# A change to a kernel

A Trainium2 kernel in raw Bass. Each change is traced through the code before it is run; then its result is given, and at the end why.

## The inputs

From the reference program:

~~~python
D_MODEL = 1024
BATCH = 1
SEQ = 512
DEPTH = 1
N_META = 16
GRID_W = 64
NA_WIN_ROWS = 8
NA_WIN_COLS = 16
NA_HEADS = 8
NA_HEAD_DIM = 64
NA_WIDTH = NA_HEADS * NA_HEAD_DIM
GLA_HEADS = 4
GLA_DK = 64
GLA_DV = 128
GLA_KW = GLA_HEADS * GLA_DK
GLA_VW = GLA_HEADS * GLA_DV
GLA_GATE_RANK = 16
GLA_GATE_TAU = 16.0
GLA_CHUNK = 64
MIX_WIDTH = NA_WIDTH + GLA_VW
IN_COLS = 3 * NA_WIDTH + 2 * GLA_KW + 2 * GLA_VW + 2 * GLA_GATE_RANK
D_FF = 2816
CONV_W = 3
RMS_EPS = 1e-6
N_HEADS = 8
HEAD_DIM = 64
ATTN_WIDTH = N_HEADS * HEAD_DIM
IDX_HEADS = 8
IDX_DIM = 64
TOPK_MAX = 256
Q_BLOCK = 128
CONV_CH = 512
CONV_WIDTH = 31
D_FF_2 = -(-8 * D_MODEL // (3 * 256)) * 256
N_MOD = 6
EPS = 1e-6
_drawn_inputs = setup_inputs
def setup_inputs(seed=0):
    out = dict(first_inputs(seed))
    for name, value in second_inputs(seed + 1).items():
        if name != "x":
            out[name + "_2"] = value
    return out
def setup_inputs(seed=0):
    import zlib
    import numpy as np
    out = dict(_drawn_inputs(seed))
    spreads = {}
    factors = {'ffn_conv_b': 3.201,
     'norm_mix_g_2': 8.0,
     'b_dw_2': 23.913,
     'conv_ln_g_2': 37.753,
     'conv_ln_b_2': 39.032,
     'norm_ffn_g_2': 8.0,
     'b_ada_2': 4.335,
     'norm_final_g_2': 7.697}
    for name, (base, spread) in spreads.items():
        noise = np.random.default_rng([zlib.crc32(name.encode()), seed]).standard_normal(out[name].shape)
        drawn = base * np.exp(spread * noise) if base else spread * noise
        out[name] = __import__('jax').numpy.asarray(drawn.astype(out[name].dtype))
    for name, factor in factors.items():
        out[name] = (out[name] * factor).astype(out[name].dtype)
    return out
~~~

## The kernel

This version passes the check below. Parts that the changes do not touch are left out, as marked.

~~~python
import numpy as np
import concourse.bass as bass
from concourse import mybir
from contextlib import ExitStack
F32 = mybir.dt.float32
F32R = mybir.dt.float32r
I32 = mybir.dt.int32
ALU = mybir.AluOpType
ACT = mybir.ActivationFunctionType
AX = mybir.AxisListType
P = 128
D = 1024
KD = D // P
SEQ = 512
META = 16
T = META + SEQ
EPS = 1e-6
GRID_W, GRID_R = 64, 8
NA_H, DH = 8, 64
GLA_H, DK, DV, CHUNK = 4, 64, 128, 64
# ... lines 21 to 23 left out
JF = DFF // P
# ... lines 25 to 28 left out
FT = T - FT0
# ... lines 30 to 34 left out
ADA_EARLY = 40
# ... lines 36 to 53 left out
NUNIT = _at
T0 = {}
_at = 0
for _n, _w in UNITS:
    T0[_n] = _at
# ... lines 59 to 66 left out
def na_places(a):
    c0, W = na_window(a)
    body, meta = (META, 0) if a < 2 else (0, 8 * W)
    bias = (0, 272, 288, 688)[a]
# ... lines 71 to 94 left out
def build(nc, wstream, ada, hT, vecs, consts, masks, scanm, bias, up, out):
    ctx = ExitStack()
    with ctx:
        def sb(name, shape, at, dt=F32):
            return nc.alloc_sbuf_tensor_at(name, shape, dt, offset=at)
# ... lines 100 to 107 left out
        uhi = sb("uhi", [P, KD, T], at, F32R); at += KD * T * 4
        ulo = sb("ulo", [P, KD, T], at, F32R); at += KD * T * 4
# ... lines 110 to 114 left out
        ones = sb("ones", [P, P], at); at += 512
        small = sb("small", [P, 160], at); at += 640
        A0 = -(-at // 64) * 64
        def arena(offset):
            return A0 + offset
# ... lines 120 to 136 left out
        kendT = sb("kendT", [P, 5, 512], arena(o))
        vglT = sb("vglT", [P, 4, T], arena(o)); o += 10240
        vgl = sb("vgl", [P, 5, 512], arena(o))
# ... lines 140 to 146 stand in the diff
        kend = sb("kend", [P, 4, T], arena(o))
        oT = sb("oT", [P, 4, T], arena(o)); o += 8448
# ... lines 149 to 158 left out
        kgl = sb("kgl", [P, 2, T], arena(o)); o += 4224
        tx = sb("tx", [P, 4, T], arena(0)); o += 4224
# ... lines 161 to 167 stand in the diff
        gmask = sb("gmask", [P, 2, P], arena(o), I32); o += 1024
        S = sb("S", [P, 2, NCHUNK, 2, DV], arena(GATES))
# ... lines 170 to 178 left out
        FB = 90112
# ... lines 180 to 190 left out
        ada_acc = [sb(f"ada_acc{i}", [P, 1024], arena(FB + 4096 * i)) for i in range(5)]
# ... lines 192 to 232 left out
        G = ctx.enter_context(nc.psum_tensor("G", [P, 2, 2, 512], F32))
        B4 = ctx.enter_context(nc.psum_tensor("B4", [P, 4, 512], F32))
        def norm_halves(W):
            return (1, W) if W <= 512 else (2, W // 2)
        ROWS4 = [(0, META + SEQ // 2), (META + SEQ // 2, SEQ // 2)]
        NORMS = {"mix_pre": (0, T), "mix_post": (1, FT), "ffn_pre": (2, FT), "ffn_post": (3, SEQ),
                 "mix2": (4, SEQ), "ffn2": (5, SEQ), "final": (6, SEQ)}
        ADDED = ("mix_pre", "mix_post", "ffn_post", "ffn2", "final")
        HALVED = ("mix_post", "ffn_post", "ffn2", "final")
        HW = SEQ // 2
        HALF_SQUARED = {"mix_post": 2, "ffn_post": 6, "ffn2": 11, "final": 14}
        MIX2_ROOT = 9
        EARLY = 3
# ... lines 246 to 251 stand in the diff
            return {"mix_pre": (sq1, None, rstd1), "ffn_post": (sq3, ub3, rstd3),
                    "mix2": (sq4, ub4, rstd4), "ffn_pre": (sq2, None, rstdf)}.get(norm, (sq2, ub2, rstd2))
        def square_depth(norm):
            return 3 if norm == "mix_pre" else 2
        block = ctx.enter_context(nc.Block())
        @block.sync
        def _(sp):
# ... lines 259 to 274 left out
            sp.dma_start(ones[:, :], consts[:, P:2 * P]).then_inc(s["ones_in"], 16)
            sp.wait_ge(s["h_in1"], 32)
            load_unit(2)
            sp.dma_start(upt[:, :], up).then_inc(s["up_in"], 16)
# ... lines 279 to 283 left out
            for hp in range(2):
                sp.dma_start(biasn[:, hp, :, :], bias[:, hp, :, :]).then_inc(s[f"bias_in{hp}"], 16)
            def load_ada(x):
                i = x % ADA_RING
                if x >= ADA_RING:
                    sp.wait_ge(s["ada_used"], x - ADA_RING + 1)
# ... lines 290 to 292 left out
            def load_late(k):
                if k >= 2:
                    sp.wait_ge(s["ada_used"], ADA_EARLY + k - 1)
# ... lines 296 to 315 left out
        def _(pool):
            pool.memset(warm[:, :], 1.0).then_inc(s["warm_in"], 1)
            pool.wait_ge(s["unit_split"], 2)
            for n in range(2, NUNIT):
                i = n % RING
                pool.wait_ge(s["unit_hi"], n + 1)
                pool.tensor_tensor(wlo[:, i, :], raw[:, i, :], whi[:, i, :].bitcast(F32), ALU.subtract)\
                    .then_inc(s["unit_split"], 1)
        @block.tensor
        def _(pe):
# ... lines 326 to 352 stand in the diff
                else:
                    pe.wait_ge(s["sq_done"], KD * (r + 1))
                pe.matmul(B4[:, half, 0:hw], ones[:, :], sq[:, (KD - 1) % square_depth(norm), cols], start=False, stop=True)\
                    .then_inc(s["ss_ps"], 1)
            def sum_step(norm, k):
                r, W = NORMS[norm]
                nh, hw = norm_halves(W)
                pe.wait_ge(s["sq_done"], KD * r + k + 1)
# ... lines 361 to 363 left out
                last.then_inc(s["sq_used"], 1)
            def split_ready(group, k):
                pe.wait_ge(s["ulo_done"], SPLITS[group] + k + 1)
            def unit_ready(n):
                pe.wait_ge(s["unit_split"], n + 1)
            def residual_free(name, c):
                if c >= 2:
                    pe.wait_ge(s["h_done"], KD * (2 if name == "out2" else 3) + c - 1)
                else:
                    tile_free(T0[name] + c)
            def tile_free(t, at_least=2):
                pe.wait_ge(s["evac_done"], t - 1)
            def product(dst, slot, blocks, hi, lo, off, W, first=True, last=True, ready=None, halves=None):
                nh, hw = norm_halves(W)
# ... lines 378 to 388 left out
            def fm_tile(n, t, off=0, W=T, halves=None, order=range(KD)):
                unit_ready(n)
                if t >= 2:
                    tile_free(t)
# ... lines 393 to 405 stand in the diff
                            last.then_inc(s["unit_used"], 1)
            pe.wait_ge(s["warm_in"], 1)
# ... lines 408 to 420 left out
            def half_tile(dst, n, half):
                unit_ready(n)
                ins = product(dst, n % RING, [(k, k) for k in range(4 * half, 4 * half + 4)], uhi, ulo, 0, T,
                              first=(half == 0), last=(half == 1))
                if half == 1:
                    ins.then_inc(s["unit_used"], 1)
# ... lines 427 to 451 stand in the diff
            pe.wait_ge(s["evac_done"], T0["q_gl"] + 1)
            half_tile(G[:, 1], U0["k_gl"] + 1, 0)
            gate_logits(3)
            half_tile(G[:, 1], U0["k_gl"] + 1, 1)
# ... lines 456 to 460 left out
            def piece(x):
                i, r = x // 4, x % 4
# ... lines 463 to 469 stand in the diff
                    ins.then_inc(s["unit_used"], 1)
            for i in range(4):
                unit_ready(U0["v_gl"] + i)
                pe.wait_ge(s["evac_done"], T0["k_gl"] + 1 + i)
                product(G[:, i % 2], (U0["v_gl"] + i) % RING, [(k, k) for k in range(KD)], uhi, ulo, 0, T)\
# ... lines 475 to 479 left out
            pe.wait_ge(s["evac_done"], T0["v_gl"] + 4)
# ... lines 481 to 567 left out
            def na_scores(st):
                hp, a = st // 4, st % 4
                c0, W = na_window(a)
# ... lines 571 to 581 left out
            def na_transposes(st):
                c0, W, body, meta, _bias = na_places(st % 4)
# ... lines 584 to 597 left out
            def na_values(st):
                hp, a = st // 4, st % 4
                c0, W = na_window(a)
# ... lines 601 to 703 left out
            n, t, hw = U0["w_o"] + 7, T0["w_o"] + 7, FT // 2
# ... lines 705 to 725 left out
            def ffn_out(name, before_tile):
                before = 0 if name == "ffn_out" else JF
                def part_ready(k):
                    pe.wait_ge(s["ylow_done"], before + k + 1)
                for c in range(KD - 1):
                    t = T0[name] + c
                    for x in range(3):
# ... lines 733 to 737 left out
                        product(G[:, t % 2], n % RING, [(k - BLK * x, k) for k in ks], yhi, ylo, 0, SEQ,
                                first=(x == 0), last=(x == 2), ready=(lambda i: part_ready(BLK * x + i)) if c == 0 else None).then_inc(s["unit_used"], 1)
# ... lines 740 to 760 left out
                        last.then_inc(s["tile_half"], 1)
                sum_half(norm, 1)
# ... lines 763 to 771 stand in the diff
                r = NORMS["mix2"][0]
                for k in range(KD):
                    if half == 0:
                        pe.wait_ge(s["sqh_done"], k + 1)
# ... lines 776 to 785 stand in the diff
                fm_tile(U0["u2"] + i, T0["u2"] + i, 0, SEQ)
                if i == 3:
                    mod_part(4, ada_acc[4])
# ... lines 789 to 810 left out
            for e in range(24):
# ... lines 812 to 825 left out
                if e == 7:
                    pe.wait_ge(s["ln_added"], 3)
                    pe.matmul(G[:, 1, 1, :], ones[:, :], lnt[:, 0, :], start=True, stop=True).then_inc(s["ln_ps"], 1)
# ... lines 829 to 906 left out
            for i in range(8):
                n, hi, lo = U0["proj2"] + i, (ch, ah)[i % 2], (cl, al)[i % 2]
                unit_ready(n)
                if i == 0:
                    pe.wait_ge(s["cl_done"], 4)
                    pe.wait_ge(s["evac_done"], T0["proj2"])
# ... lines 913 to 915 left out
                for ct in range(2):
                    t = T0["proj2"] + 2 * i + ct
                    pe.wait_ge(s["evac_done"], t - 3)
# ... lines 919 to 921 left out
            pe.wait_ge(s["evac_done"], T0["out2"])
            two_tiles(U0["out2"], T0["out2"], lambda k: pe.wait_ge(s["ml_done"], k + 1), mh, ml, W=SEQ)
            for i in range(2, 8):
# ... lines 925 to 929 left out
                else:
                    product(G[:, t % 2, 0:1], n % RING, [(k, k) for k in range(KD)], mh, ml, 0, HW).then_inc(s["tile_half"], 1)
# ... lines 932 to 940 left out
        def _(act):
            rounded = [0]
            def hi_through(n):
                while rounded[0] <= min(n, NUNIT - 1):
                    m = rounded[0]
                    act.wait_ge(s[f"unit_in{m % RING}"], 16 * (m // RING) + 16)
                    act.activation(whi[:, m % RING, :], raw[:, m % RING, :], ACT.Copy).then_inc(s["unit_hi"], 1)
                    rounded[0] += 1
            def ln_and_exp():
                nc.scalar.preload_act_table_set("natural_log_exp_and_others")
            def square(norm, k, src):
                r, W = NORMS[norm]
# ... lines 953 to 959 stand in the diff
            def root(norm):
                r, W = NORMS[norm]
                nh, hw = norm_halves(W)
                rstd = scratch(norm)[2]
                if norm in ADDED:
                    act.wait_ge(s["ss_ps"], ADDED.index(norm) + 1)
                else:
                    act.wait_ge(s["sq_used"], KD * (unadded(norm) + 1))
                act.activation(rstd[:, 0:W].rearrange("p (x w) -> p x w", x=nh), B4[:, 0:nh, 0:hw], ACT.Ln,
                               bias=v("eps"), scale=1.0 / D).then_inc(s["ln_done"], 1)
                act.wait_ge(s["ln_done"], r + 1)
                act.activation(rstd[:, 0:W], rstd[:, 0:W], ACT.Exp, scale=-0.5).then_inc(s["rstd_done"], 1)
# ... lines 972 to 978 stand in the diff
            def root_half(norm, half, dst=None):
                r, W = NORMS[norm]
                hw = W // 2
                rstd = scratch(norm)[2][:, hw * half:hw * half + hw]
                act.wait_ge(s["ss_ps"], 2 * HALVED.index(norm) + half + 2)
                act.activation(rstd, B4[:, half, 0:hw], ACT.Ln, bias=v("eps"), scale=1.0 / D)\
                    .then_inc(s["half_step" if half == 0 else "ln_done"], 1)
                if half == 0:
                    act.wait_ge(s["half_step"], HALF_SQUARED[norm] + 1)
                else:
                    act.wait_ge(s["ln_done"], r + 1)
                act.activation(rstd if dst is None else dst, rstd, ACT.Exp, scale=-0.5)\
                    .then_inc(s["half_step" if half == 0 else "rstd_done"], 1)
            def high_step(norm, i):
# ... lines 993 to 999 stand in the diff
                act.wait_ge(s["sq_used"], KD + half + 1)
                act.activation(rstd, B4[:, half, 0:HW], ACT.Ln, bias=v("eps"), scale=1.0 / D)\
                    .then_inc(s["half_step" if half == 0 else "ln_done"], 1)
                if half == 0:
# ... lines 1004 to 1010 stand in the diff
                n, t = U0[name] + i, T0[name] + i
                nh, hw = norm_halves(W)
                tile_ready(n)
                act.activation(dst.rearrange("p (x w) -> p x w", x=nh), G[0:rows, t % 2, 0:nh, 0:hw], func, **kw)\
                    .then_inc(s["evac_done"], 1)
# ... lines 1016 to 1018 left out
            hi_through(0)
            for k in range(KD):
                act.wait_ge(s[f"h_in{k % 4}"], 16 * (k // 4) + 16)
                act.activation(uhi[:, k, :], h[:, k, :], ACT.Copy, scale=v("mix_pre", k)).then_inc(s["uhi_done"], 1)
# ... lines 1023 to 1040 stand in the diff
                act.activation(qdec[:, j, :], kend[:, j, :], ACT.Exp, scale=1.0 / 16).then_inc(s["gate_eb"], 1)
                act.activation(kinv[:, j, :], kend[:, j, :], ACT.Exp, scale=-1.0 / 16).then_inc(s["gate_eb"], 1)
                ends = (META - 1, META + CHUNK - 1) if j < 2 else (0, META)
                act.activation(dec[:, j, 0:1], kend[:, j, ends[0]:ends[0] + 1], ACT.Exp, scale=1.0 / 16)
                act.activation(dec[:, j, 1:NCHUNK], kend[:, j, ends[1]:ends[1] + CHUNK * (NCHUNK - 2) + 1:CHUNK], ACT.Exp,
                               scale=1.0 / 16)
                act.wait_ge(s["gate_b"], 2 * j + 2)
                act.activation(tx[:, j, :], tx[:, j, :], ACT.Exp, scale=1.0 / 16).then_inc(s["gate_ed"], 1)
# ... lines 1049 to 1062 left out
            def after_piece(x):
                if x % 4 == 3:
                    i = x // 4
                    hi_through(U0["mixed"] + i + RING - 1)
                    if i == 4:
                        act.wait_ge(s["evac_done"], T0["mixed"] + 4)
# ... lines 1069 to 1073 left out
            for i in range(5):
                n = P if i < 4 else META
                act.wait_ge(s["vgl_ps"], i + 1)
                act.activation(vgl[0:n, i, :], B4[0:n, i % 4, :], ACT.Copy).then_inc(s["vgl_done"], 1)
# ... lines 1078 to 1080 left out
            for i in range(5):
                n = P if i < 4 else META
                act.wait_ge(s["kend_ps"], i + 1)
                act.activation(kendT[0:n, i, :], B4[0:n, (i + 1) % 4, :], ACT.Copy).then_inc(s["kendT_done"], 1)
# ... lines 1085 to 1099 left out
            for hh in range(GLA_H):
                act.wait_ge(s["gss_ps"], hh + 1)
                bank = G[:, 1, :, 0:T // 2] if hh == 2 else B4[:, 2 * (hh % 3 % 2):2 * (hh % 3 % 2) + 2, 0:T // 2]
                act.activation(grs[:, hh, :].rearrange("p (x w) -> p x w", x=2), bank, ACT.Ln,
                               bias=v("eps"), scale=1.0 / DV).then_inc(s["gln_done"], 1)
# ... lines 1105 to 1108 left out
            def na_exp(st):
# ... lines 1110 to 1114 left out
                for par in range(2):
                    act.activation(sc[:, st % 3, par, 0:8 * W + META], sc[:, st % 3, par, 0:8 * W + META], ACT.Exp,
                                   bias=nmx[:, 2 * (st % 3) + par:2 * (st % 3) + par + 1],
# ... lines 1118 to 1179 left out
            act.activation(rstdn[:, :].rearrange("p (x w) -> p x w", x=2), B4[:, 0:2, 0:T // 2], ACT.Ln,
                           bias=v("eps"), scale=1.0 / 512).then_inc(s["na_ln"], 1)
# ... lines 1182 to 1300 left out
            for i in range(4):
                evac("q2", i, q2[:, i, :], W=SEQ)
                if i == 1:
                    act.wait_ge(s["wi2_ps"], 1)
                    act.activation(wi2[:, :, :], G[:, 0, 1, 0:32].rearrange("p (a n) -> p a n", a=4), ACT.Copy,
                                   scale=8 ** -0.5).then_inc(s["wi2_done"], 1)
# ... lines 1307 to 1365 left out
            for st in range(19):
# ... lines 1367 to 1375 left out
                if st >= 5 and st % 4 == 1:
# ... lines 1377 to 1380 left out
                    act.activation(rb[:, :], B4[:, 2 + (b + 1) % 2, :], ACT.Copy).then_inc(s["rb_done"], 1)
# ... lines 1382 to 1384 left out
            act.wait_ge(s["evac_done"], T0["gb2"] + 8)
            for half in sgb:
                act.activation(half[:, :, :], half[:, :, :], ACT.Sigmoid).then_inc(s["sgb_done"], 1)
            for i in range(4):
                for br in range(2):
# ... lines 1390 to 1393 left out
                    for ct in range(2):
                        t = T0["proj2"] + 4 * i + 2 * br + ct
                        act.activation(yab[:, 2 * br + ct, :], G[:, t % 2, (t // 2) % 2, :], ACT.Copy)\
                            .then_inc(s["evac_done"], 1)
                for ct in range(2):
                    c = 2 * i + ct
                    act.wait_ge(s["mrg_done"], c + 1)
                    act.activation(mh[:, c, :], yab[:, ct, :], ACT.Copy).then_inc(s["mh_done"], 1)
            def residual_tiles(name, per, norm):
                before = KD * (2 if name == "out2" else 3)
                ln_and_exp()
                for c in range(KD - 1):
                    hi_through(U0[name] + per * c + RING - 2 + per)
                    act.wait_ge(s["h_done"], before + c + 1)
                    square(norm, c, h[:, c, META:T])
                for half in range(2):
                    if half == 0:
                        act.wait_ge(s["h_half"], KD + HALVED.index(norm) - 1)
                    else:
                        act.wait_ge(s["h_done"], before + KD)
                    square_half(norm, half, h[:, KD - 1, META + HW * half:META + HW * half + HW])
                    if half == 0:
# ... lines 1416 to 1422 stand in the diff
            for i in range(2, len(STEPS)):
                high_step("ffn2", i)
# ... lines 1425 to 1432 left out
        def _(dve):
            step = [0]
            def link(ins):
                step[0] += 1
                ins.then_inc(s["dve_step"], 1)
# ... lines 1438 to 1458 stand in the diff
                    if i < len(STEPS):
                        norm_step(norm, i)
                    if i >= 1:
                        low_step(norm, i - 1)
                dve.wait_ge(s["ulo_done"], SPLITS[norm] + len(STEPS))
            def add_square(norm, k):
# ... lines 1465 to 1471 stand in the diff
                dve.tensor_tensor(acc[:, 0:W], sq[:, 0, 0:W] if k == 1 else acc[:, 0:W], sq[:, k % depth, 0:W], ALU.add)\
                   .then_inc(s["sq_added"], 1)
            def split_unit(n):
                dve.wait_ge(s["unit_hi"], n + 1)
                dve.tensor_tensor(wlo[:, n, :], raw[:, n, :], whi[:, n, :].bitcast(F32), ALU.subtract)\
                   .then_inc(s["unit_split"], 1)
            def first_low(k):
                dve.wait_ge(s["uhi_done"], k + 1)
                dve.scalar_tensor_tensor(ulo[:, k, :], h[:, k, :], v("mix_pre", k), uhi[:, k, :].bitcast(F32),
                                         ALU.mult, ALU.subtract).then_inc(s["ulo_done"], 1)
            dve.wait_ge(s["pre_in"], 16)
            split_unit(0)
            first_low(0)
# ... lines 1485 to 1492 stand in the diff
            def normed_qkv(name, i, dst, bank):
                dve.wait_ge(s["unit_used"], U0[name] + i + 1)
# ... lines 1495 to 1502 stand in the diff
                dve.wait_ge(s["gate_ps"], j + 1)
                dve.tensor_scalar(tx[:, j, :].rearrange("p (x w) -> p x w", x=2), B4[:, 2 * b:2 * b + 2, 0:T // 2],
                                  v("gate_bias", j), None, ALU.add).then_inc(s["gate_x"], 1)
            def gate_scan(j):
                b, fwd = j % 2, j < 2
# ... lines 1508 to 1517 stand in the diff
                dve.tensor_tensor(tx[:, j, META:T].rearrange("p (c n) -> p c n", n=CHUNK),
                                  body[:, :, e1:e1 + 1].broadcast_to([P, NCHUNK - 1, CHUNK]), body, ALU.subtract)
                dve.tensor_tensor(tx[:, j, 0:META], kend[:, j, e0:e0 + 1].broadcast_to([P, META]), kend[:, j, 0:META],
                                  ALU.subtract).then_inc(s["gate_b"], 1)
            def gate_out(j):
# ... lines 1523 to 1527 left out
                dve.tensor_tensor(kend[:, j, :], kgl[:, hp, :], tx[:, j, :], ALU.mult).then_inc(s["kend_done"], 1)
            dve.wait_ge(s["gla_in"], 16)
            dve.wait_ge(s["vec_in"], 16)
            gate_in(0)
# ... lines 1532 to 1552 stand in the diff
                dve.tensor_tensor(dst[:, 0:META], G[:, 0, 0, 0:META], rstd1[:, 0:META], ALU.mult)
                if MIXED[i][0] == "k":
                    dve.tensor_tensor(dst[:, T:T + META], G[:, 0, 0, 0:META], rstd1[:, 0:META], ALU.mult)
                dve.tensor_tensor(dst[:, META:T].rearrange("p (c x r) -> p x r c", x=2, r=4),
                                  both[:, :, 0:256].rearrange("p x (r c) -> p x r c", r=4),
                                  rstd1[:, META:T].rearrange("p (x r c) -> p x r c", x=2, r=4), ALU.mult).then_inc(s["evac_done"], 1)
# ... lines 1559 to 1612 left out
            def na_soft(st):
                hp, a = st // 4, st % 4
                c0, W, body, meta, first = na_places(a)
# ... lines 1616 to 1724 left out
                    dve.tensor_tensor(h[:, q, FT0:T], h[:, q, FT0:T], ub2[:, q % 2, 0:FT], ALU.add).then_inc(s["h_done"], 1)
# ... lines 1726 to 1772 left out
            def ada_step(x, block, acc):
                k = x % KD
                part = B4[:, 0:2, :].rearrange("p a b -> p (a b)") if x < ADA_EARLY else acc[:, :]
# ... lines 1776 to 1784 left out
            for k in range(1, KD):
                while x < ada_by(3 * k + 5):
                    part = x // KD
# ... lines 1788 to 1794 left out
            dve.scalar_tensor_tensor(gm2, mod[:, 8:16], 1.0, v("mix2", 0, 8), ALU.add, ALU.mult).then_inc(s["modv_done"], 1)
# ... lines 1796 to 1831 left out
                    dve.scalar_tensor_tensor(gf2, mod[:, 32:40], 1.0, v("ffn2", 0, 8), ALU.add, ALU.mult).then_inc(s["modv_done"], 1)
# ... lines 1833 to 1960 left out
            def add_residual(name, per, scale, norm):
                before = KD * (2 if name == "out2" else 3)
# ... lines 1963 to 1970 left out
                for half in range(2):
                    cols = slice(META + HW * half, META + HW * half + HW)
                    if half == 0:
                        dve.wait_ge(s["tile_half"], HALVED.index(norm) + 1)
# ... lines 1975 to 1978 left out
                    dve.scalar_tensor_tensor(h[:, c, cols], G[:, t % 2, half, 0:HW], scale(c), h[:, c, cols],
                                             ALU.mult, ALU.add).then_inc(s["h_half" if half == 0 else "h_done"], 1)
                    if half == 0 and norm == "final":
                        dve.wait_ge(s["h_done"], before + KD - 1)
                        finish(0)
                dve.wait_ge(s["h_done"], before + KD)
# ... lines 1985 to 1987 left out
            for p in range(JF):
                dve.wait_ge(s["evac_done"], T0["ffn_in2"] + 2 * p + 2)
# ... lines 1990 to 1994 left out
            dve.wait_ge(s["mod_ps"], 6)
# ... lines 1996 to 1999 left out
def _columns(w, cols):
    cols = list(cols)
    units = []
    for i in range(0, len(cols), P):
        c = cols[i:i + P]
        u = np.zeros((P, KD, P), np.float32)
        u[:, :, :len(c)] = w[:, c].reshape(KD, P, len(c)).transpose(1, 0, 2)
        units.append(u.reshape(P, KD * P))
    return units
# ... lines 2009 to 2016 left out
    return w[:, 256 * i:256 * (i + 1)].reshape(4, P, 2, P).transpose(1, 2, 0, 3).reshape(P, BLK * P)
def layout(x):
    f = {k: np.asarray(a) for k, a in x.items()}
# ... lines 2020 to 2026 stand in the diff
    stream += _columns(f["w_o"][0], range(D))
    ffn = [c for j in range(JF) for half in (0, DFF) for c in range(half + P * j, half + P * (j + 1))]
    stream += _columns(f["w_ffn_in"][0], ffn) + _deep(f["w_ffn_out"][0])
    q2, k2, v2, qi, ki, wi, u2, ga, gb = np.cumsum([0, 512, 512, 512, 512, 64, 8, 1024, 1024])
# ... lines 2031 to 2039 left out
    stream = np.stack(stream[:NUNIT])
# ... lines 2041 to 2067 left out
    bias = np.zeros((P, NA_H, 48, 8), np.float32)
    for q in range(P):
        bias[q] = rpb[:, 7 - q % 8:15 - q % 8, 15 - q // 8:63 - q // 8].transpose(0, 2, 1)
    tables = np.zeros((P, NA_H, 960), np.float32)
    for a in (0, 1, 3):
        lo, W, body, _meta, at = na_places(a)
# ... lines 2074 to 2077 left out
        tables[:, :, at + body:at + body + 8 * W] = \
            np.where(seen[:, None, :, None], bias[:, :, w0:w0 + W], np.float32(-1e30)).reshape(P, NA_H, 8 * W)
    bias = tables.reshape(P, 4, 2, 960)
# ... lines 2081 to 2086 stand in the diff
def kernel(**inputs):
    import concourse.bacc as bacc
    from concourse.bass_utils import run_bass_kernel_spmd
# ... lines 2090 to 2097 left out
~~~

## The check

Each version is built for the chip and then run in the instruction-level simulator with its race detector on. The run must end, and the outputs must be finite and agree with the reference within bounds. A version can fail by a data race, a semaphore race, a deadlock, NaN or inf, wrong values, a read of memory that it has not written, or a refusal by the build. The simulator fills memory that was never written with NaN and refuses most reads of bytes that still belong to an earlier tile. The race detector takes semaphore waits and drains, with what follows from them, as order. Queue order serves between TensorE's matmuls and transposes, except in the row-tile case below; on another engine it does not order a compute instruction's write after an earlier compute instruction's read, whatever the distance. It also counts as data races, when nothing orders them, two engines on one PSUM bank and 32-partition quadrant, reads included; two matmuls from different row tiles of one tiling mode into one bank and quadrant; and two Pool instructions in which different Q7 cores both read or both write the same 16 partitions, the cores being counted from each operand's start partition. A wait on an engine's compute instruction covers its earlier compute instructions. Most reads of SBUF or PSUM bytes last written under another tensor's name are refused, padding included.

## Change 1, to the kernel above

~~~diff
--- before.py
+++ after.py
@@ -140,7 +140,9 @@
         otT = sb("otT", [P, 4, T], arena(o))
         sqm = sb("sqm", [P, 4, META], arena(o + 8448)); o += 10240
         sg = sb("sg", [P, 4, T], arena(o))
-        zT = sb("zT", [32, T], arena(o))
+        zT = sb("zT", [P, T], arena(o))
+        zs = sb("zs", [P, T], arena(o + 6336), F32R)
+        sum1 = sb("sum1", [P, 2, T], arena(o + 2112), F32R)
         sq1 = sb("sq1", [P, 3, T], arena(o + 2112)); o += 8448
         biasn = sb("biasn", [P, 2, 2, 960], arena(o)); o += 15360
         KEND = o
@@ -161,7 +163,9 @@
         te = sb("te", [P, 2, T], arena(o)); o += 4224
         scan_keep = sb("scan_keep", [P, 2, T], arena(o)); o += 4224
         rstd1 = sb("rstd1", [P, T], arena(o)); o += 2112
-        upt = sb("upt", [32, 512], arena(o)); o += 2048
+        upt = sb("upt", [P, 512], arena(o)); o += 2048
+        ups = sb("ups", [P, 512], arena(o), F32R)
+        ones_r = sb("ones_r", [P, P], arena(o + 2048), F32R)
         Amat = sb("Amat", [P, 2, 512], arena(o)); o += 4096
         warm = sb("warm", [P, 256], arena(o - 1024))
         dec = sb("dec", [P, 4, NCHUNK], arena(o)); o += 192
@@ -246,6 +250,11 @@
         STEPS = [(k, 0, HW) for k in range(EARLY)] + [(k, HW, HW) for k in range(EARLY)] + [(k, 0, SEQ) for k in range(EARLY, KD)]
         SPLITS = {"mix_pre": 0, "mix": 8, "ffn_pre": 16, "mix2": 24, "ffn2": 24 + len(STEPS)}
         GLA_FIRST = (4, 5, 6, 7, 0, 1, 2, 3)
+        def added_before(norm):
+            i = ADDED.index(norm)
+            return (KD - 2) * i + (1 if i else 0)
+        def normed_bank(i):
+            return G[:, (1 - (T0["out2"] + KD - 1) + i) % 2, 1, :]
         def unadded(norm):
             return sum(1 for n, (r, _w) in NORMS.items() if n not in ADDED and r < NORMS[norm][0])
         def scratch(norm):
@@ -326,27 +335,20 @@
             def keep_running(n, w=ones, u=vec):
                 for _i in range(n):
                     pe.matmul(B4[:, 3, 256:512], w[:, 0:P], u[:, 0:256], start=True, stop=True)
-            def sum_added(norm):
-                nh, hw = norm_halves(NORMS[norm][1])
-                pe.wait_ge(s["sq_added"], (KD - 2) * (ADDED.index(norm) + 1))
-                for x in range(nh):
-                    pe.matmul(B4[:, x, 0:hw], ones[:, :], scratch(norm)[2][:, x * hw:(x + 1) * hw],
-                              start=True, stop=False)
-            def sum_last(norm):
-                r, W = NORMS[norm]
-                nh, hw = norm_halves(W)
-                pe.wait_ge(s["sq_done"], KD * (r + 1))
-                for x in range(nh):
-                    last = pe.matmul(B4[:, x, 0:hw], ones[:, :],
-                                     scratch(norm)[0][:, (KD - 1) % square_depth(norm), x * hw:(x + 1) * hw],
-                                     start=False, stop=True)
+            def sum_first():
+                pe.wait_ge(s["act_step"], 2)
+                pe.wait_ge(s["gate_low"], 1)
+                for x in range(2):
+                    for part in range(2):
+                        last = pe.matmul(B4[:, x, 0:T // 2], ones_r[:, :], sum1[:, part, x * (T // 2):(x + 1) * (T // 2)],
+                                         start=(part == 0), stop=(part == 1))
                 last.then_inc(s["ss_ps"], 1)
             def sum_half(norm, half):
                 r, W = NORMS[norm]
                 sq, _ub, acc = scratch(norm)
                 hw = W // 2
                 cols = slice(hw * half, hw * half + hw)
-                pe.wait_ge(s["sq_added"], (KD - 2) * (ADDED.index(norm) + 1))
+                pe.wait_ge(s["sq_added"], added_before(norm) + KD - 2)
                 pe.matmul(B4[:, half, 0:hw], ones[:, :], acc[:, cols], start=True, stop=False)
                 if half == 0:
                     pe.wait_ge(s["half_step"], HALF_SQUARED[norm])
@@ -393,13 +395,16 @@
                 product(G[:, t % 2], n % RING, [(k, k) for k in order], uhi, ulo, off, W, halves=halves)\
                     .then_inc(s["unit_used"], 1)
             def two_tiles(n, t, ready, hi=uhi, lo=ulo, off=0, W=T, halves=None, order=range(KD)):
-                for x in range(2):
-                    unit_ready(n + x)
-                    if t + x >= 2:
-                        tile_free(t + x)
                 for i, k in enumerate(order):
-                    ready(k)
+                    if i:
+                        ready(k)
                     for x in range(2):
+                        if i == 0:
+                            unit_ready(n + x)
+                            if t + x >= 2:
+                                tile_free(t + x)
+                            if x == 0:
+                                ready(k)
                         last = product(G[:, (t + x) % 2], (n + x) % RING, [(k, k)], hi, lo, off, W,
                                        first=(i == 0), last=(i == KD - 1), halves=halves)
                         if i == KD - 1:
@@ -427,25 +432,23 @@
             q_last = U0["q_gl"] + 1
             half_tile(B4[:, 2:4], q_last, 0)
             pe.wait_ge(s["ones_in"], 16)
-            sum_added("mix_pre")
-            sum_last("mix_pre")
+            sum_first()
             half_tile(B4[:, 2:4], q_last, 1)
             def gate_logits(j):
                 if j == 0:
-                    pe.wait_ge(s["up_in"], 16)
                     pe.wait_ge(s["ln_done"], 1)
-                    pe.wait_ge(s["evac_done"], T0["z"] + 1)
+                    pe.wait_ge(s["gate_low"], 4)
                 elif j == 1:
                     pe.wait_ge(s["evac_done"], T0["q_gl"] + 2)
                 else:
                     pe.wait_ge(s["gate_x"], j - 1)
                 for x in range(2):
-                    last = pe.matmul(B4[:, 2 * (j % 2) + x, 0:T // 2], upt[:, j * P:(j + 1) * P],
-                                     zT[:, x * (T // 2):(x + 1) * (T // 2)], start=True, stop=True)
+                    last = pe.matmul(B4[:, 2 * (j % 2) + x, 0:T // 2], ups[:, j * P:(j + 1) * P],
+                                     zs[:, x * (T // 2):(x + 1) * (T // 2)], start=True, stop=True)
                 last.then_inc(s["gate_ps"], 1)
-            gate_logits(0)
             pe.wait_ge(s["evac_done"], T0["z"] + 1)
             half_tile(G[:, 0], U0["k_gl"], 0)
+            gate_logits(0)
             gate_logits(1)
             half_tile(G[:, 0], U0["k_gl"], 1)
             gate_logits(2)
@@ -463,7 +466,7 @@
                 n, t = U0["mixed"] + i, T0["mixed"] + i
                 if r == 0:
                     unit_ready(n)
-                    pe.wait_ge(s["evac_done"], t)
+                    pe.wait_ge(s["evac_done"], t if i else t - 1)
                 ins = product(G[:, 0], n % RING, [(k, k) for k in (2 * r, 2 * r + 1)], uhi, ulo, 0, T,
                               first=(r == 0), last=(r == 3), halves=None if MIXED[i][0] == "g" else ROWS4)
                 if r == 3:
@@ -763,9 +766,12 @@
             def mod_part(part, acc):
                 pe.wait_ge(s["ada_used"], KD * (part + 1))
                 for k in range(KD):
-                    last = pe.matmul(B4[:, 2 if part < 2 else 3, KD * part + k:KD * part + k + 1],
-                                     acc[:, k * P:(k + 1) * P], ones[:, 0:1], start=True, stop=True)
-                last.then_inc(s["mod_ps"], 1)
+                    mod_chunk(part, acc, k)
+            def mod_chunk(part, acc, k):
+                last = pe.matmul(B4[:, 2 if part < 2 else 3, KD * part + k:KD * part + k + 1],
+                                 acc[:, k * P:(k + 1) * P], ones[:, 0:1], start=True, stop=True)
+                if k == KD - 1:
+                    last.then_inc(s["mod_ps"], 1)
             ffn_in("ffn_in", "ffn_pre", FT)
             ffn_out("ffn_out", tile_free)
             def mix2_sums(half):
@@ -776,10 +782,13 @@
                     else:
                         pe.wait_ge(s["sq_done"], KD * r + k + 1)
                     last = pe.matmul(B4[:, half, 0:HW], ones[:, :], sqh[:, half, k, :], start=(k == 0), stop=(k == KD - 1))
-                last.then_inc(s["sq_used"], 1)
+                    if k == KD - 1:
+                        last.then_inc(s["sq_used"], 1)
+                    if half == 1:
+                        for part in (2, 3):
+                            mod_chunk(part, ada_acc[part], k)
             mix2_sums(0)
-            mod_part(2, ada_acc[2])
-            mod_part(3, ada_acc[3])
+            pe.wait_ge(s["ada_used"], KD * 4)
             mix2_sums(1)
             two_tiles_by_steps(U0["u2"], T0["u2"], "mix2")
             for i in range(2, 8):
@@ -953,7 +962,7 @@
                 depth = square_depth(norm)
                 if k >= depth:
                     if norm in ADDED:
-                        act.wait_ge(s["sq_added"], (KD - 2) * ADDED.index(norm) + k + 1 - depth)
+                        act.wait_ge(s["sq_added"], added_before(norm) + k + 1 - depth)
                     else:
                         act.wait_ge(s["sq_used"], KD * unadded(norm) + k - 1)
                 act.activation(scratch(norm)[0][:, k % depth, 0:W], src, ACT.Square).then_inc(s["sq_done"], 1)
@@ -972,7 +981,7 @@
             def square_half(norm, half, src):
                 depth = square_depth(norm)
                 if half == 0:
-                    act.wait_ge(s["sq_added"], (KD - 2) * ADDED.index(norm) + KD - depth)
+                    act.wait_ge(s["sq_added"], added_before(norm) + KD - depth)
                 hw = NORMS[norm][1] // 2
                 act.activation(scratch(norm)[0][:, (KD - 1) % depth, hw * half:hw * half + hw], src, ACT.Square)\
                     .then_inc(s["half_step" if half == 0 else "sq_done"], 1)
@@ -993,7 +1002,7 @@
                 k, c0, w = STEPS[i]
                 shift = mod[:, k:k + 1] if norm == "mix2" else mod[:, 24 + k:25 + k]
                 act.wait_ge(s["u_done"], len(STEPS) * {"mix2": 0, "ffn2": 1}[norm] + i + 1)
-                act.activation(uhi[:, k, c0:c0 + w], scratch(norm)[1][:, i % 2, 0:w], ACT.Identity, bias=shift)\
+                act.activation(uhi[:, k, c0:c0 + w], normed_bank(i)[:, 0:w], ACT.Identity, bias=shift)\
                     .then_inc(s["uhi_done"], 1)
             def mix2_root(half):
                 rstd = rstd4[:, HW * half:HW * half + HW]
@@ -1004,7 +1013,8 @@
                     act.wait_ge(s["half_step"], MIX2_ROOT)
                 else:
                     act.wait_ge(s["ln_done"], NORMS["mix2"][0] + 1)
-                act.activation(rstd, rstd, ACT.Exp, scale=-0.5).then_inc(s["half_step" if half == 0 else "rstd_done"], 1)
+                act.activation(B4[:, 2, HW * half:HW * half + HW], rstd, ACT.Exp, scale=-0.5)\
+                    .then_inc(s["half_step" if half == 0 else "rstd_done"], 1)
             def tile_ready(n):
                 act.wait_ge(s["unit_used"], n + 1)
             def evac(name, i, dst, func=ACT.Copy, rows=P, W=T, ahead=RING - 1, **kw):
@@ -1023,18 +1033,27 @@
                 if k == 0:
                     hi_through(1)
                 square("mix_pre", k, h[:, k, :])
+            hi_through(2)
+            act.wait_ge(s["ones_in"], 16)
+            act.activation(ones_r[:, :], ones[:, :], ACT.Copy).then_inc(s["act_step"], 1)
+            act.wait_ge(s["sq_added"], KD - 1)
+            act.activation(sum1[:, 0, :], rstd1[:, :], ACT.Copy).then_inc(s["act_step"], 1)
             hi_through(3)
+            act.wait_ge(s["up_in"], 16)
+            act.activation(ups[:, :], upt[:, :], ACT.Copy).then_inc(s["act_step"], 1)
             act.wait_ge(s["vec_in"], 16)
             root("mix_pre")
+            act.wait_ge(s["evac_done"], T0["z"] + 1)
+            act.activation(zs[:, :], zT[:, :], ACT.Copy).then_inc(s["act_step"], 1)
             def gate_log(j):
                 b = j % 2
                 if j >= 2:
-                    act.wait_ge(s["gate_low"], j - 1)
+                    act.wait_ge(s["gate_low"], 4 + j - 1)
                 act.wait_ge(s["gate_x"], j + 1)
                 act.activation(te[:, b, :], tx[:, j, :], ACT.Abs).then_inc(s["act_step"], 1)
-                act.wait_ge(s["act_step"], 2 * j + 1)
+                act.wait_ge(s["act_step"], 4 + 2 * j + 1)
                 act.activation(te[:, b, :], te[:, b, :], ACT.Exp, scale=-1.0).then_inc(s["act_step"], 1)
-                act.wait_ge(s["act_step"], 2 * j + 2)
+                act.wait_ge(s["act_step"], 4 + 2 * j + 2)
                 act.activation(te[:, b, :], te[:, b, :], ACT.Ln, bias=1.0).then_inc(s["gate_ln"], 1)
             def gate_exp(j):
                 act.wait_ge(s["gate_b"], 2 * j + 1)
@@ -1416,7 +1435,7 @@
                         hi_through(U0[name] + per * KD + RING - 2)
                     elif norm == "ffn2":
                         high_step(norm, 1)
-                    root_half(norm, half)
+                    root_half(norm, half, B4[:, 2, HW * half:HW * half + HW] if norm == "ffn2" else None)
                     if half == 0 and norm == "ffn2":
                         high_step(norm, 0)
             residual_tiles("out2", 1, "ffn2")
@@ -1438,21 +1457,21 @@
                 dve.wait_ge(s["dve_step"], step[0])
             def norm_step(norm, i):
                 k, c0, w = STEPS[i]
-                _sq, ub, rstd = scratch(norm)
                 gain = gm2[:, k:k + 1] if norm == "mix2" else gf2[:, k:k + 1]
                 if i == 0:
+                    dve.wait_ge(s["h_done"], KD * 2 if norm == "mix2" else KD * 3 - 1)
                     dve.wait_ge(s["half_step"], MIX2_ROOT + 1 if norm == "mix2" else HALF_SQUARED["ffn2"] + 2)
                 elif i == EARLY:
                     dve.wait_ge(s["rstd_done"], NORMS[norm][0] + 1)
                 if i >= 2:
                     dve.wait_ge(s["ulo_done"], SPLITS[norm] + i - 1)
-                dve.scalar_tensor_tensor(ub[:, i % 2, 0:w], h[:, k, META + c0:META + c0 + w], gain, rstd[:, c0:c0 + w],
+                dve.scalar_tensor_tensor(normed_bank(i)[:, 0:w], h[:, k, META + c0:META + c0 + w], gain, B4[:, 2, c0:c0 + w],
                                          ALU.mult, ALU.mult).then_inc(s["u_done"], 1)
             def low_step(norm, i):
                 k, c0, w = STEPS[i]
                 shift = mod[:, k:k + 1] if norm == "mix2" else mod[:, 24 + k:25 + k]
                 dve.wait_ge(s["uhi_done"], SPLITS[norm] + i + 1)
-                dve.scalar_tensor_tensor(ulo[:, k, c0:c0 + w], scratch(norm)[1][:, i % 2, 0:w], shift,
+                dve.scalar_tensor_tensor(ulo[:, k, c0:c0 + w], normed_bank(i)[:, 0:w], shift,
                                          uhi[:, k, c0:c0 + w].bitcast(F32), ALU.add, ALU.subtract).then_inc(s["ulo_done"], 1)
             def normalise(norm, first):
                 for i in range(first, len(STEPS) + 1):
@@ -1465,7 +1484,7 @@
                 r, W = NORMS[norm]
                 sq, _ub, acc = scratch(norm)
                 depth = square_depth(norm)
-                before = (KD - 2) * ADDED.index(norm)
+                before = added_before(norm)
                 dve.wait_ge(s["sq_done"], KD * r + k + 1)
                 if k >= 2:
                     dve.wait_ge(s["sq_added"], before + k - 1)
@@ -1485,8 +1504,12 @@
             split_unit(1)
             for k in range(1, KD):
                 first_low(k)
-                if k < KD - 1:
-                    add_square("mix_pre", k)
+                add_square("mix_pre", k)
+            dve.wait_ge(s["act_step"], 2)
+            dve.tensor_tensor(sum1[:, 1, :], rstd1[:, :], sum1[:, 0, :].bitcast(F32), ALU.subtract).then_inc(s["gate_low"], 1)
+            dve.wait_ge(s["act_step"], 3)
+            for rows in (slice(32, 64), slice(96, 128)):
+                dve.tensor_tensor(ups[rows, :], upt[rows, :], ups[rows, :].bitcast(F32), ALU.subtract).then_inc(s["gate_low"], 1)
             def normed(dst, bank, rows=P):
                 dve.tensor_tensor(dst.rearrange("p (x w) -> p x w", x=2), bank[0:rows, :, 0:T // 2],
                                   rstd1[0:rows, :].rearrange("p (x w) -> p x w", x=2), ALU.mult).then_inc(s["evac_done"], 1)
@@ -1495,8 +1518,10 @@
                 normed(dst[:, i, :], bank)
             dve.wait_ge(s["rstd_done"], 1)
             dve.wait_ge(s["unit_used"], U0["z"] + 1)
-            normed(zT[:, :], G[:, 0], 32)
+            normed(zT[:, :], G[:, 0])
             normed_qkv("q_gl", 0, qgl, G[:, 1])
+            dve.wait_ge(s["act_step"], 4)
+            dve.tensor_tensor(zs[64:128, :], zT[64:128, :], zs[64:128, :].bitcast(F32), ALU.subtract).then_inc(s["gate_low"], 1)
             normed_qkv("q_gl", 1, qgl, B4[:, 2:4])
             def gate_in(j):
                 b = j % 2
@@ -1508,10 +1533,12 @@
                 dve.wait_ge(s["gate_ln"], j + 1)
                 dve.scalar_tensor_tensor(tx[:, j, :], tx[:, j, :], 0.0, te[:, b, :], ALU.min, ALU.subtract)\
                    .then_inc(s["gate_low"], 1)
-                dve.wait_ge(s["gate_low"], j + 1)
+                dve.wait_ge(s["gate_low"], 4 + j + 1)
                 flip = slice(None) if fwd else slice(None, None, -1)
                 dve.tensor_tensor_scan(kend[:, j, flip], scan_keep[:, j // 2, flip], tx[:, j, flip], 0.0,
                                        ALU.mult, ALU.add).then_inc(s["gate_b"], 1)
+            def gate_rest(j):
+                fwd = j < 2
                 dve.wait_ge(s["gate_b"], 2 * j + 1)
                 e0, e1 = (META - 1, CHUNK - 1) if fwd else (0, 0)
                 body = kend[:, j, META:T].rearrange("p (c n) -> p c n", n=CHUNK)
@@ -1532,21 +1559,25 @@
             gate_in(1)
             gate_scan(0)
             normed_qkv("k_gl", 0, kgl, G[:, 0])
+            gate_rest(0)
             gate_scan(1)
+            gate_rest(1)
             gate_in(2)
             gate_in(3)
+            normed_qkv("k_gl", 1, kgl, G[:, 1])
             dve.wait_ge(s["evac_done"], T0["k_gl"] + 1)
             gate_out(0)
-            normed_qkv("k_gl", 1, kgl, G[:, 1])
             gate_scan(2)
+            normed_qkv("v_gl", 0, vglT, G[:, 0])
+            gate_rest(2)
             dve.wait_ge(s["evac_done"], T0["k_gl"] + 2)
             gate_out(1)
-            normed_qkv("v_gl", 0, vglT, G[:, 0])
+            normed_qkv("v_gl", 1, vglT, G[:, 1])
             gate_scan(3)
+            gate_rest(3)
             gate_out(2)
-            normed_qkv("v_gl", 1, vglT, G[:, 1])
+            normed_qkv("v_gl", 2, vglT, G[:, 0])
             gate_out(3)
-            normed_qkv("v_gl", 2, vglT, G[:, 0])
             normed_qkv("v_gl", 3, vglT, G[:, 1])
             def evac_columns(i, dst):
                 both = G[:, 0].rearrange("p x w -> p (x w)")[:, META:META + 992].rearrange("p (x w) -> p x w", x=2)
@@ -2020,7 +2051,7 @@
     w1, w2 = f["w_in"][0], f["w_in_2"][0]
     o = np.cumsum([0, 512, 512, 512, 256, 256, 512, 512, 32])
     r = lambda a, n=None: range(o[a], o[a + 1])
-    stream = _columns(w1, r(7)) + _columns(w1, r(3)) + _columns(w1, r(4)) + _columns(w1, r(5))
+    stream = _columns(w1, list(r(7)) * 4) + _columns(w1, r(3)) + _columns(w1, r(4)) + _columns(w1, r(5))
     part = {"q": 0, "k": 1, "v": 2, "g": 6}
     for kind, i in MIXED:
         stream += _columns(w1, r(part[kind])[P * i:P * (i + 1)])
@@ -2081,6 +2112,7 @@
     up = np.zeros((32, 512), np.float32)
     up[:RANK, :256] = f["gla_gate_up_fwd"][0]
     up[RANK:, 256:] = f["gla_gate_up_bwd"][0]
+    up = np.tile(up, (4, 1))
     ada = np.ascontiguousarray(f["w_ada_2"][0].reshape(KD, P, NMOD, D).transpose(2, 0, 1, 3).reshape(-1, P, D))
     return {"wstream": stream, "ada": ada, "hT": h, "vecs": vecs, "consts": consts, "masks": masks,
             "scanm": keep, "bias": bias, "up": up}
~~~

### Trace

1. Hunks in order.
- 140: `zT` grows to 128 partitions; new F32R `zs` at o+6336 and `sum1` at o+2112, over `sq1`.
- 161: `upt` 128 partitions; new `ups`, `ones_r` over `Amat`/`warm`.
- 246: `added_before`, `normed_bank` (G[:, ·, 1]).
- 326: `sum_first` replaces `sum_added`/`sum_last`; `sum_half` count.
- 393: `two_tiles` waits moved into the loop.
- 427: `gate_logits` reads `ups`, `zs`, waits `gate_low` 4; logits 0 moved later.
- 463: `piece` wait lowered by one for i = 0.
- 763, 776: `mod_chunk` interleaved in `mix2_sums(1)`, bank B4[3].
- 953, 972: `sq_added` counts.
- 993, 1004, 1416: `high_step` reads PSUM; rstd goes to B4[:, 2].
- 1023: four ScalarE copies on `act_step`; offsets +4.
- 1438: `norm_step`/`low_step` use PSUM; new `h_done` wait.
- 1465, 1485, 1495: seventh add, low parts, `normed` on 128 rows.
- 1508, 1532: `gate_rest`, VectorE reordering.
- 2020, 2081: z columns and `up` repeated four times.

2. Bytes. One row of T floats is 528·4 = 2112. `zT` 0–2112, `sq1` 2112–8448 with slots at 2112, 4224, 6336. `sum1` 2112–6336 covers slots 0, 1; `zs` 6336–8448 is slot 2. From `Amat`'s start: `ups` 0–2048, `ones_r` 2048–2560, `warm` 3072–4096. These three are disjoint, and no offset grows.

3. `sq_added`. mix_pre adds k = 1..7, giving 7. `added_before`: 0, 7, 13, 19, 25. `sum_half("mix_post")` waits 7+6 = 13, its last add. ScalarE `square` k = 7 of mix_pre waits 5: slot 1 held k = 4, read by add 4, covered. `add_square` k = 7 waits `sq_done` 8 and `sq_added` 6. Any literal use of the old count would be in lines left out.

4. Does `sum1` overwrite squares still being read? `act.wait_ge(s["sq_added"], KD - 1)` precedes the write of `sum1[:, 0]` and later `zs`, so all adds are done. That add waited `sq_done` 8, which orders ScalarE's own earlier squares. VectorE writes `sum1[:, 1]` after `act_step` 2, which follows the same wait. `sum_first` waits `act_step` 2 and `gate_low` 1, covering `ones_r`, both parts. `root` overwrites `rstd1` after `ss_ps` 1, which follows both readers of `rstd1` through those two waits. Ordered throughout.

5. Counts. `act_step`: `ones_r` 1, `sum1` 2, `ups` 3, `zs` 4, then gate logs 4+2j+1. `gate_low`: `sum1` 1, `ups` rows 2 and 3, `zs` 4, scans 4+j+1. One engine increments each in the printed lines. The in-place lows wait `act_step` 3 and 4. `gate_logits(0)` waits `gate_low` 4, which stands in for the removed `up_in` and `evac_done` waits, since `zs` follows `evac_done` T0["z"]+1.

6. Arithmetic of the split. `ups` quadrants: hi, lo, hi, lo. `zs` quadrants: hi, hi, lo, lo. The 128-row contraction gives hi·hi + lo·hi + hi·lo + lo·lo, the full product. Each subtract has both SBUF inputs starting on the same partition (32, 96, 64), as NCC_IBIR297 requires. The declared DRAM shape of `up` lies in lines left out.

7. Cycle at the gates? VectorE: `normed(zT)` needs rstd and unit z; `q_gl` 0; waits `act_step` 4, which needs only the z evacuation; `gate_low` 4; `q_gl` 1. TensorE: k_gl half 0, logits 0 (`gate_low` 4), logits 1 (`evac_done` T0["q_gl"]+2). Logits 0 writes B4[0:2] after `ln_done` 1. Logits 3 and k_gl 1's second half need `gate_x` 2 at most, and VectorE's `gate_in(3)`, then `normed_qkv("k_gl", 1)`, depend on those and, through the two scans ahead of them, on `gate_ln` 1 and 2, which ScalarE's gate logs give after `gate_x` 1 and 2. No cycle.

8. Evacuation order stays k0, k1, v0..v3, so `evac_done` values keep their meaning. `gate_b` stays scan j → 2j+1, rest j → 2j+2. `gate_rest` waits 2j+1 before overwriting `tx`. `gate_out(0)` waits k0's evacuation, `gate_out(1)` waits T0["k_gl"]+2. The `gate_ed` waits of `gate_out` are left out.

9. `piece`, i = 0: is G[:, 0] free? With mixed following v_gl, t−1 = T0["v_gl"]+3 means v2, the last user of G[:, 0], is evacuated; v3 sits in G[:, 1], other banks. The printed `pe.wait_ge(s["evac_done"], T0["v_gl"] + 4)` comes later. Closed, given that unit order.

10. `two_tiles`: both tiles still get `unit_ready` and `tile_free` before their first product, and `ready(k)` precedes x = 0. Equivalent.

11. Mod chunks. Parts 2, 3 write B4[3] columns 16–31, single start/stop matmuls, alongside an accumulation in B4[1], a different bank. `ada_used` 32 is waited first. `mod_ps` 3 and 4 fire at k = 7. The first VectorE steps use `gm2` and `mod[:, 0:8]`, parts 0 and 1, so the delay forms no cycle.

12. B4[2] at mix2. Parts 0, 1 were written to B4[2] columns 0–15. ScalarE's Exp into B4[2] follows `sq_used` from `mix2_sums(0)`. Whether the copy of `mod` out of B4[2] precedes it depends on lines left out.

13. ScalarE against VectorE on B4[2]. The Trainium skill, "PSUM — Partial Sum Buffer", states that two engines on one bank and quadrant collide even at disjoint columns. STEPS 0–2 read columns 0:256 on VectorE; ScalarE's half-1 Exp writes columns 256:512 of the same bank, all 128 partitions. For ffn2 ScalarE runs: `root_half` 0, `high_step(0)`, `square_half` 1, `high_step(1)`, `root_half` 1. `high_step(1)` waits `u_done` 11+2, so steps 0 and 1 are finished before the Exp. Step 2 is not: its only wait is `ulo_done` SPLITS+1, given by `low_step(0)`, and `rstd_done` is waited only at `i == EARLY` = 3.

14. Does the half-1 chain order step 2? The Exp follows `ss_ps` from `sum_half(1)`, which waits `sq_done`, which follows `h_done` before+KD. If VectorE issued step 2 before that last residual add, the wait would cover it. The new wait `KD * 3 - 1` = 23 for ffn2, against 24 at the end of `add_residual`, indicates that step 0 runs before the half-1 add. The printed hook there covers only "final"; lines 1975–1978 and 1985–1987, holding the ffn2 calls and `first`, are left out. With EARLY = 3 early steps issued before the add, step 2 is covered; with two, it is not. `normed_bank` bears on it: out2's last tile sits in G[t%2], half 1 in bank [t%2, 1]. i = 0 gives the other parity, i = 1 gives parity t%2, the bank holding the half-1 product. So step 1 must follow the half-1 add, or it would destroy that product, and step 2 follows step 1. Step 2 therefore comes after the last `h_done` increment, and that chain cannot cover it.

15. Remaining cover for step 2. ScalarE before the half-1 Exp waits `u_done` 13, `ss_ps`, `ln_done`. TensorE's `sum_half(1)` waits `sq_added` and `sq_done`, neither of which follows step 2. Step 2 in turn knows ScalarE only up to `high_step(0)`. No printed wait orders the read of B4[2, 0:256] with the write of B4[2, 256:512]. The mix2 sequence on ScalarE is left out and shows the same shape.

16. G banks. `normed_bank(i)` reuse at distance two is closed by `ulo_done` i−1; `high_step` and `low_step` are chained by `u_done` and `uhi_done`. The next projection writes 512 columns into G[·, 0], not bank 1. VectorE reads one PSUM tensor in each instruction and writes fp32, which is legal.

17. Weighing. The early changes close on printed waits. The open item is B4[2], shared by VectorE's step 2 and ScalarE's half-1 Exp with no order in the printed lines, independent of schedule. An unprinted wait could close it. The forecast is a PSUM bank race.

Verdict before the run: it fails with a data race (chance of passing: 30 in 100).

### Result

The version failed with a data race.

~~~text
PsumBankConflict: PSUM bank conflict (core 0): Activation WRITE(B4) and the earlier DVE READ(B4) both use PSUM bank 6, partitions 0-31, and nothing orders them: the earlier instruction is DVE instruction #998 and engine Activation is only synchronized with DVE instructions through #996.
Prior Instruction I-14401 : DVE TensorScalarPtr wait:S[ulo_done]>=36 out=[dt.float32@G_set+512:[[2048, 128], [1, 256]]] in=[dt.float32@h_49_set+1072:[[4224, 128], [1, 256]], dt.float32@small_58_set+66:[[160, 128], [1, 1]], dt.float32@B4_set+1024:[[2048, 128], [1, 256]]] op0=AluOpType.mult reverse0=False op1=AluOpType.mult reverse1=False apply_transpose=False is_tensor_scalar_addr=False is_scalar_tensor_tensor=True is_tensor_tensor_scan=False negate_second_output=False  update:S[u_done]++1
Current Instruction I-11888 : ACT Activation wait:S[ln_done]>=6 out=[dt.float32@B4_set+1280:[[2048, 128], [1, 256]]] in=[dt.float32@rstd2_114_set+256:[[528, 128], [1, 256]], 0, -0.5, 0] func=ActivationFunctionType.Exp  update:S[rstd_done]++1
~~~

## Trying a fix

Steps 13 to 15 found this. `ulo_done` 36 is SPLITS 35 + 1, and `h` offset 1072 is 2·528 + 16: step 2, VectorE #998. Bank 6's `B4` 1280 is ScalarE's half-1 Exp, ordered only through #996. A repair can make it wait for `u_done` 11 + 3 = 14.

~~~diff
--- before.py
+++ after.py
@@ -1436,4 +1436,5 @@
                     elif norm == "ffn2":
                         high_step(norm, 1)
+                        act.wait_ge(s["u_done"], len(STEPS) + EARLY)
                     root_half(norm, half, B4[:, 2, HW * half:HW * half + HW] if norm == "ffn2" else None)
                     if half == 0 and norm == "ffn2":
~~~

The wait for 14 puts all three early reads of `B4[:, 2]` before the Exp; step 3 already waits for `rstd_done`. Step 2 needs `low_step(0)`, hence `high_step(0)`, which ScalarE issues earlier, so no cycle appears. The message calls step 2's read the earlier access, so it does not need the Exp. The mix2 order is left out, but likely passed before this report. A later hidden fault in ffn2 or values is the remaining risk. Chance of passing: 85 in 100.

The patched version passed the check.

The run confirms the wait and its count of 14; the patched version was not run on a chip. The patch cures the fault: ScalarE's half-1 Exp now follows step 2's read. Placed before `root_half`, the wait also holds back the Ln, which reads another bank and did not need it. `mix2_root` got no wait and passed, so the check asked for no further one; the forecast's word on mix2 was a marked guess at left-out lines.

## Why change 1 failed

In the passing kernel rstd lay in SBUF, where disjoint halves needed no order. The change put both halves into one PSUM bank. By the Trainium skill, "PSUM — Partial Sum Buffer", order is owed there by bank and quadrant, not by address. By that page an overlap on a chip raises a collision error and can corrupt the read, while a write that collided only with a read landed intact.

The trace in hindsight. Steps 13 and 15 decided it, on the ffn2 pair. Step 14 placed step 2 after the half-1 add partly by inference; the report bears out that no wait orders the pair and settles the doubt left in step 17. Step 15's "same shape" for mix2 was a guess over left-out lines: the patched version adds no wait in `mix2_root` and passes, so the race that it suggests there is not borne out. Steps 3, 6, 8, 9 and 12 rested partly on left-out lines, so step 17's "close on printed waits" said too much; the patched version keeps that code and the check accepts it. Step 1 sets `ups` and `ones_r` over `warm` as well as `Amat`; by step 2's bytes they overlap `Amat`, not `warm`.

To carry over. When a buffer moves from SBUF into PSUM, check that any two accesses by different engines to one bank and 32-partition quadrant are ordered, reads and disjoint columns included. Here the write of the second half had to follow the reads of the first half that do not wait for it. Count the semaphore value up to the last such reader.
